# A change to a kernel

A Trainium2 kernel in raw Bass for eight cores. Each change is traced through the code before it is run; then its result is given, and at the end why.

## The inputs

From the reference program:

~~~python
D_MODEL = 1024
BATCH = 4
SEQ = 8192
DEPTH = 1
D_MIX = D_MODEL
D_POOL = D_MIX // 2
D_CONV = D_MIX - D_POOL
POOL_WINDOWS = (2, 4, 8, 16)
N_POOL_GROUPS = len(POOL_WINDOWS)
POOL_GROUP_W = D_POOL // N_POOL_GROUPS
CONV_WIDTH = 31
LN_EPS = 1e-5
DEEPNORM_ALPHA = (2.0 * DEPTH) ** 0.25
DEEPNORM_BETA = (8.0 * DEPTH) ** -0.25
IN_SPLITS = (D_POOL, D_POOL, 2 * D_CONV, D_CONV)
D_IN = sum(IN_SPLITS)
def setup_inputs(seed: int = 0) -> dict:
    key = jax.random.key(seed)
    ks = jax.random.split(key, 20)
    f32 = jnp.float32
    nrm = lambda k, shape, s: (jax.random.normal(k, shape, f32) * s)
    inputs = {
        "x": nrm(ks[0], (BATCH, SEQ, D_MODEL), 1.0),
        "c": nrm(ks[1], (BATCH, D_MODEL), 1.0),
        "w_ada": nrm(ks[2], (D_MODEL, 3 * D_MODEL), 0.5 * D_MODEL ** -0.5),
        "b_ada": nrm(ks[3], (3 * D_MODEL,), 0.01),
        "w_in": nrm(ks[4], (D_MODEL, D_IN), D_MODEL ** -0.5),
        "b_in": nrm(ks[5], (D_IN,), 0.01),
        "w_pool": nrm(ks[6], (N_POOL_GROUPS, POOL_GROUP_W, POOL_GROUP_W), DEEPNORM_BETA * POOL_GROUP_W ** -0.5),
        "b_pool": nrm(ks[7], (N_POOL_GROUPS, POOL_GROUP_W), 0.01),
        "ls_pool": 1.0 + nrm(ks[8], (D_POOL,), 0.02),
        "w_dw": nrm(ks[9], (CONV_WIDTH, 1, D_CONV), CONV_WIDTH ** -0.5),
        "b_dw": nrm(ks[10], (D_CONV,), 0.01),
        "ln_conv_g": 1.0 + nrm(ks[11], (D_CONV,), 0.02),
        "ln_conv_b": nrm(ks[12], (D_CONV,), 0.01),
        "w_pw": nrm(ks[13], (D_CONV, D_CONV), DEEPNORM_BETA * D_CONV ** -0.5),
        "b_pw": nrm(ks[14], (D_CONV,), 0.01),
        "w_out": nrm(ks[15], (D_MIX, D_MODEL), DEEPNORM_BETA * D_MIX ** -0.5),
        "b_out": nrm(ks[16], (D_MODEL,), 0.01),
        "ln_post_g": 1.0 + nrm(ks[17], (D_MODEL,), 0.02),
        "ln_post_b": nrm(ks[18], (D_MODEL,), 0.01),
    }
    return inputs
~~~

## The kernel

This version passes the check below. Parts that the changes do not touch are left out, as marked.

~~~python
import numpy as np
from contextlib import ExitStack
import concourse.bass as bass
import concourse.mybir as mybir
from concourse.bass_utils import run_bass_kernel_spmd
F32 = mybir.dt.float32
BF16 = mybir.dt.bfloat16
AF = mybir.ActivationFunctionType
ALU = mybir.AluOpType
AX = mybir.AxisListType
D = 1024
DIN = 2560
SEQ = 8192
NCORES = 8
TOK = 4096
TT = 512
NSUB = TT // 128
NT = TOK // TT
# ... lines 19 to 29 left out
EPS = 1e-5
POOLW = (2, 4, 8, 16)
C_C, C_BIN, C_BPOOL, C_LS, C_LNG, C_LNB, C_BPW, C_MASK, C_INVC, C_BADA, C_BDW = (
# ... lines 33 to 39 stand in the diff
    "d_win0", "d_win1", "d_win2", "d_win3", "d_win4", "d_wpool", "d_wpw", "d_gpb", "d_wout",
    "d_v8", "d_cn", "d_ht",
# ... lines 42 to 48 stand in the diff
)
def pf_groups():
    order = [("mod", 0, 0)]
    for k in range(NT):
        b = k - 1
        order += [("sig", k, j) for j in range(4)]
        if k == 0:
            order += [("sigh", 0, j) for j in range(4)]
        order += [("a", k, j) for j in range(4)]
        if k == 0:
            order += [("ah", 0, j) for j in range(4)]
# ... lines 60 to 79 stand in the diff
    return order
def freed_by(key):
    kind, k, i = key
    if kind in ("u", "za", "sig", "zb"):
        return kind, 4 * k + i + 1
    if kind in ("uh", "sigh", "gate"):
# ... lines 86 to 101 left out
def build_nc():
    nc = bass.Bass("TRN2", target_bir_lowering=False)
    def din(name, shape):
        return nc.dram_tensor(name, shape, F32, kind="ExternalInput").ap()
# ... lines 106 to 114 left out
    w_out = din("w_out", [D, D])
    y = nc.dram_tensor("y", [TOK, D], F32, kind="ExternalOutput").ap()
    with ExitStack() as es:
        def sb(name, shape, dt):
            return es.enter_context(nc.sbuf_tensor(name, shape, dt))
        def ps(name, shape, dt):
            return es.enter_context(nc.psum_tensor(name, shape, dt))
        S = {n: es.enter_context(nc.semaphore(n)) for n in SEMS}
        colt = sb("colt", [128, NCOL], F32)
        bprow = sb("bprow", [128, D], BF16)
        gpbt = sb("gpbt", [128, 2 * D], F32)
# ... lines 126 to 132 left out
        modcol = sb("modcol", [128, 16], F32)
        zcol = sb("zcol", [128, 16], BF16)
        bmask = sb("bmask", [128, 4], F32)
        win = sb("win", [128, 8, DIN], BF16)
        wout = sb("wout", [128, 8, D], BF16)
        wpw = sb("wpw", [128, 4, 512], BF16)
# ... lines 139 to 147 stand in the diff
        ubuf = sb("ubuf", [128, 4, W], F32)
        scr = [sb("scr%d" % i, [128, W], F32) for i in range(2)]
        vsrc = sb("vsrc", [128, NPH, 4, VW], BF16)
        v8 = sb("v8", [128, 8, 4, VW], BF16)
# ... lines 152 to 165 left out
        yb, ya, szb, sza, pooled, lnv, sig = [av(i) for i in range(7)]
        xnf = xn[:].rearrange("p a b -> p (a b)")
        ybl, yal = [xnf[:, i * 4 * TT:(i + 1) * 4 * TT].rearrange("p (a b) -> p a b", b=TT) for i in range(2)]
        def ybk(k):
# ... lines 170 to 175 stand in the diff
        hTh = pooled[:, 0, 0:8 * HL].rearrange("p (c t) -> p c t", t=HL)
        hsig = pooled[:, 1, 0:4 * HL].rearrange("p (c t) -> p c t", t=HL)
        xnh = pooled[0:HL].rearrange("p a b -> p (a b)")[:, D:2 * D]
        rep = yb.rearrange("p a b -> p (a b)")[:, 0:D].rearrange("p (c n) -> p c n", n=128)
        pF = [ps("pF%d" % i, [128, 512], F32) for i in range(8)]
        pT = [pF[6 + i][:].bitcast(BF16) for i in range(2)]
# ... lines 182 to 186 left out
        before = {}
# ... lines 188 to 190 left out
        def bank(kind, k, i):
            return pF[place[kind, k, i]]
        def col(c, n=1):
            return colt[:, c:c + n]
        def phases(ap):
            return ap.rearrange("p (t q) -> p q t", q=NPH)
        identf = scr[1][:, 0:128]
        blkf = scr[1][:, 128:256].rearrange("p (a b) -> p a b", b=NC16)
        repi = scr[1][:, 256:256 + NC16]
        wtabt = ubuf[:].rearrange("p a b -> p (a b)").bitcast(BF16)[:, 0:32 * ND * NPH]
# ... lines 201 to 215 stand in the diff
            i = n - 4 * (NT - 1)
            if i < 0:
                r = n % NF
# ... lines 219 to 224 left out
        def sp(e):
            def load_x(n):
                xt, _, _, _, _, _, sem, _, last = xslot(n)
                if last is not None:
                    e.wait_ge(S["xn"], last + 1)
                if n == 0:
                    e.dma_start(out=xt[0:HL, :], in_=x[0:HL, :]).then_inc(S[sem], 16)
                else:
                    r0 = HL + (n - 1) * 128
                    e.dma_start(out=xt, in_=x[r0:r0 + 128, :]).then_inc(S[sem], 16)
            def load_f(n):
                ft, _, _, _, _, _, sem, _, st, _ = fslot(n)
                i = n - 4 * (NT - 1)
                if i == 3:
                    e.wait_ge(S["pooled"], 4 * NT)
                elif i >= 0:
                    e.wait_ge(S["xn"], 4 * NT + 1)
                elif n >= NF:
                    e.wait_ge(S[st], 16 * (n // NF))
# ... lines 244 to 247 left out
            def store(n):
                ft, _, _, _, _, _, _, _, st, _ = fslot(n)
                i = n - 4 * (NT - 1)
                if i < 2:
                    e.wait_ge(S["aff"], n + 1)
                    e.dma_start(out=y[n * 128:(n + 1) * 128, :], in_=ft).then_inc(S[st], 16)
                else:
                    for h in range(2):
                        e.wait_ge(S["affd"], 2 * (i - 2) + h + 1)
                        e.dma_start(out=y[n * 128:(n + 1) * 128, h * 512:(h + 1) * 512],
                                    in_=ft[:, h * 512:(h + 1) * 512]).then_inc(S[st], 16)
            def to_phases(k):
# ... lines 260 to 262 left out
                else:
                    e.wait_ge(S["halov"], k)
                    e.wait_ge(S["cv"], 4 * k)
# ... lines 266 to 268 left out
            def transpose_x(k):
                e.wait_ge(S["ip"], 20 * k)
                e.wait_ge(S["xn"], 5 + 4 * k)
                for s in range(NSUB):
                    e.dma_start_transpose(out=hT[:, :, s * 128:(s + 1) * 128],
                                          in_=xn[:, s, :]).then_inc(S["d_ht"], 16)
            def to_channels(k):
                e.wait_ge(S["cnorm"], k + 1)
                for q in range(NPH):
                    e.dma_start(out=cnb[:, q].rearrange("p j t -> p (j t)"),
                                in_=cbf[NC16 * q:NC16 * (q + 1)].rearrange("p (g j) t -> p g (j t)", j=4)
                                ).then_inc(S["d_cn"], 16)
# ... lines 281 to 291 stand in the diff
                    store(4 * (b - 1) + 3)
                if b >= 0:
                    for s in range(4):
# ... lines 295 to 298 left out
                if k == NT - 1:
                    for s in range(3):
                        load_f(4 * k + s)
                if 0 < k < NT - 1:
# ... lines 303 to 308 stand in the diff
                    load_f(4 * k + 3)
                if b >= 0:
                    store(4 * b)
# ... lines 312 to 317 left out
            for r in range(NF):
                e.wait_ge(S["d_st%d" % r], 16 * (NT - 1))
            for r in range(4):
                e.wait_ge(S["d_stl%d" % r], 16 if r < 2 else 32)
        def pe(e):
            def take(kind, k, i):
                if before[kind, k, i] is not None:
                    sem, count = freed_by(before[kind, k, i])
                    e.wait_ge(S[sem], count)
                return bank(kind, k, i)
            def transposes(k, q):
                if q == 0:
                    e.wait_ge(S["xn"], 5 + 4 * k)
# ... lines 331 to 334 left out
                if q >= 2:
                    if k == 0:
                        e.wait_ge(S["htr"], 2 * (q - 1))
                    else:
                        e.wait_ge(S["ht"], 8 * (k - 1) + 2 * (q - 1))
                for c in (2 * q, 2 * q + 1):
                    for s in range(NSUB):
                        ins = e.transpose(
                            out=pT[q % 2][:, (c % 2) * 512 + s * 128:(c % 2) * 512 + (s + 1) * 128],
                            in_=xn[:, s, c * 128:(c + 1) * 128], identity=ident[:])
                ins.then_inc(S["tr"], 1)
            def in_proj(kind, k, i, m):
                if k == 0:
# ... lines 348 to 354 stand in the diff
                                   start=(kc == 0), stop=(kc == 7))
                ins.then_inc(S["ip"], 1)
            def in_proj_halo(kind, i, m):
                e.wait_ge(S["htm"], 16)
# ... lines 359 to 364 left out
            def conv(k, i):
                if i == 0:
                    e.wait_ge(S["d_v8"], 128 * (k + 1))
                if k == 0:
                    e.wait_ge(S["wconv"], 2 * i + 2)
# ... lines 370 to 376 left out
                ins.then_inc(S["cv"], 1)
            def stats(k):
                e.wait_ge(S["cvo"], 4 * k + 4)
                bk = take("st", k, 0)
                for gr in range(32):
                    e.matmul(bk[:, 0:NV], lhsT=blk[:], rhs=cbf[:, gr, :], start=(gr == 0), stop=(gr == 31))
                e.wait_ge(S["csq"], 4 * k + 4)
                for gr in range(32):
                    ins = e.matmul(bk[:, NV:2 * NV], lhsT=blk[:], rhs=csq[:, gr, :],
                                   start=(gr == 0), stop=(gr == 31))
                ins.then_inc(S["st"], 1)
# ... lines 388 to 403 left out
            def out_proj(b, i):
                s, h = i // 2, i % 2
                if i == 0:
                    e.wait_ge(S["yb"], 4 * b + 4)
                    e.wait_ge(S["ya"], 4 * b + 4)
                    if b == 0:
                        e.wait_ge(S["fold"], 8)
                        e.wait_ge(S["bprow"], 2)
                bk = take("op", b, i)
                for kc in range(8):
                    lhs = (yak(b)[:, kc, s * 128:(s + 1) * 128] if kc < 4
                           else ybk(b)[:, kc - 4, s * 128:(s + 1) * 128])
                    e.matmul(bk[:], lhsT=lhs, rhs=wout[:, kc, h * 512:(h + 1) * 512], start=(kc == 0), stop=False)
                e.matmul(bk[:], lhsT=onesbf[:], rhs=bprow[:, h * 512:(h + 1) * 512],
                         start=False, stop=True).then_inc(S["op"], 1)
            e.wait_ge(S["init"], 1)
            e.wait_ge(S["xn"], 1)
# ... lines 421 to 428 left out
            e.wait_ge(S["init"], 5)
            e.matmul(bk[:, 0:16], lhsT=ident[:], rhs=zcol[:], start=True, stop=False)
            for kc in range(8):
                e.wait_ge(S["d_wa%d" % kc], 16)
# ... lines 433 to 435 left out
            ins.then_inc(S["mod"], 1)
            for k in range(NT):
# ... lines 438 to 450 left out
                if k == 1:
                    e.wait_ge(S["rep"], 8)
                    e.wait_ge(S["d_wg"], 16)
                    for h in range(2):
                        bk = take("gate", 0, h)
                        for kc in range(8):
# ... lines 457 to 481 stand in the diff
                        stats(k)
                        for i in range(2, 8):
                            out_proj(b, i)
# ... lines 485 to 496 stand in the diff
                        group_linear(k, g)
                    out_proj(b, 6)
                    out_proj(b, 7)
                    for i in range(8):
                        out_proj(k, i)
        def act(e):
            def norm_x(n):
                xt, _, _, _, rs, nm, _, _, _ = xslot(n)
                np_ = HL if n == 0 else 128
                dst = xnh if n == 0 else xn[:, (n - 1) % 4, :]
                t = (n - 1) // 4
                if t == 1 or t == 2:
                    e.wait_ge(S["tr"], 4 * t)
                elif t > 2:
                    e.wait_ge(S["d_ht"], 64 * (t - 2))
                e.wait_ge(S["l_nm"], n + 1)
                e.activation(out=dst, in_=xt[0:np_, :], func=AF.Identity, bias=nm[0:np_, :],
                             scale=rs[0:np_, :]).then_inc(S["xn"], 1)
            def std_x(n):
                _, _, mv, ve_, _, _, _, _, _ = xslot(n)
                np_ = HL if n == 0 else 128
                e.wait_ge(S["l_mv"], n + 1)
                e.activation(out=ve_[0:np_, :], in_=mv[0:np_, 1:2], func=AF.Sqrt, bias=epst[0:np_, :],
                             scale=1.0).then_inc(S["l_ve"], 1)
            def h_out(k, c):
                e.wait_ge(S["tr"], 4 * k + c // 2 + 1)
                if c == 0:
                    e.wait_ge(S["ip"], 20 * k)
                e.activation(out=hT[:, c, :], in_=pT[(c // 2) % 2][:, (c % 2) * 512:(c % 2 + 1) * 512],
                             func=AF.Identity, bias=modcol[:, c:c + 1],
                             scale=modcol[:, 8 + c:9 + c]).then_inc(S["ht"], 1)
            def modulate(k):
                e.wait_ge(S["d_ht"], 64 * (k - 1))
                for c in range(8):
                    e.activation(out=hT[:, c, :], in_=hT[:, c, :], func=AF.Identity, bias=modcol[:, c:c + 1],
# ... lines 532 to 540 stand in the diff
                if k > 0:
                    e.wait_ge(S["halou"], k)
                e.activation(out=ubuf[:, j, HU:W], in_=bank("u", k, j)[:], func=AF.Identity, bias=col(C_BIN + j),
# ... lines 544 to 548 left out
            def za_out(k, j):
                e.wait_ge(S["ip"], 20 * k + 12 + j + 1)
                if k > 0:
                    e.wait_ge(S["ya"], 4 * (k - 1) + j + 1)
                e.activation(out=sza[:, j, :], in_=bank("za", k, j)[:], func=AF.Silu, bias=col(C_BIN + 4 + j),
                             scale=1.0).then_inc(S["za"], 1)
            def zb_out(k, j):
                e.wait_ge(S["ip"], 20 * k + 16 + j + 1)
                if k > 0:
                    e.wait_ge(S["yb"], 4 * (k - 1) + j + 1)
                e.activation(out=szb[:, j, :], in_=bank("zb", k, j)[:], func=AF.Silu, bias=col(C_BIN + 16 + j),
                             scale=1.0).then_inc(S["zb"], 1)
            def std_c(k):
                e.wait_ge(S["var"], k + 1)
                e.activation(out=ve[:], in_=ve[:], func=AF.Sqrt, bias=epst[:], scale=1.0).then_inc(S["std"], 1)
            def lnv_out(k, j):
                e.wait_ge(S["d_cn"], 128 * (k + 1))
                e.activation(out=lnv[:, j, :].rearrange("p (q t) -> p q t", q=NPH), in_=cnb[:, :, j, :],
                             func=AF.Silu, bias=col(C_LNB + j),
                             scale=col(C_LNG + j)).then_inc(S["lnv"], 1)
            def final(n):
                ft, _, _, _, rs, nm, _, _, _, _ = fslot(n)
                e.wait_ge(S["f_nm"], n + 1)
                e.activation(out=ft, in_=ft, func=AF.Identity, bias=nm, scale=rs).then_inc(S["fin"], 1)
            def std_f(i):
                _, _, mv, ve_, _, _, _, _, _, _ = fslot(4 * (NT - 1) + i)
                e.wait_ge(S["f_mv"], 4 * (NT - 1) + i + 1)
                e.activation(out=ve_, in_=mv[:, 1:2], func=AF.Sqrt, bias=epst[:], scale=1.0).then_inc(S["f_std"], 1)
            e.wait_ge(S["d_cols"], 16)
            e.activation(out=siluc[:], in_=col(C_C, 8), func=AF.Silu).then_inc(S["siluc"], 1)
            e.activation(out=siluc16[:], in_=col(C_C, 8), func=AF.Silu).then_inc(S["siluc"], 1)
            e.wait_ge(S["init"], 4)
# ... lines 581 to 594 left out
            for c in range(8):
                e.wait_ge(S["tr"], c // 2 + 1)
                e.activation(out=hT[:, c, :], in_=pT[(c // 2) % 2][:, (c % 2) * 512:(c % 2 + 1) * 512],
                             func=AF.Identity).then_inc(S["htr"], 1)
            for k in range(NT):
                b = k - 1
                nx = 1 + 4 * (k + 1)
                more = k + 1 < NT
# ... lines 603 to 608 left out
                if k == 0:
                    for j in range(4):
                        e.wait_ge(S["iph"], j + 1)
                        e.activation(out=hsig[:, j, :], in_=bank("sigh", 0, j)[:, 0:HL], func=AF.Sigmoid,
                                     bias=col(C_BIN + 12 + j), scale=1.0).then_inc(S["sigh"], 1)
                if b >= 1:
                    final(4 * (b - 1) + 3)
# ... lines 616 to 621 stand in the diff
                        e.wait_ge(S["iph"], 8 + m + 1)
                        e.activation(out=ubuf[:, m, 0:HU], in_=bank("uh", 0, m)[:, HL - HU:HL], func=AF.Identity,
# ... lines 624 to 670 stand in the diff
            final(4 * (b - 1) + 2)
            final(4 * (b - 1) + 3)
            std_f(0)
            final(4 * b)
# ... lines 675 to 678 left out
        def dve(e):
# ... lines 680 to 685 left out
            def stats_x(n):
                xt, st, mv, _, _, _, sem, cnt, last = xslot(n)
                np_ = HL if n == 0 else 128
                e.wait_ge(S[sem], cnt)
                e.bn_stats(out=st[0:np_, 0, :], in_=xt[0:np_, 0:512])
                chain(e.bn_stats(out=st[0:np_, 1, :], in_=xt[0:np_, 512:1024]))
                if last is not None:
                    e.wait_ge(S["xn"], last + 1)
                chained()
                e.bn_aggr(out=mv[0:np_, :], in_=st[0:np_].rearrange("p a b -> p (a b)")).then_inc(S["l_mv"], 1)
            def nm_x(n):
# ... lines 697 to 701 left out
                e.wait_ge(S["l_mv"], n + 1)
                e.tensor_scalar(out=nm[0:np_, :], in0=mv[0:np_, 0:1], scalar1=rs[0:np_, :], scalar2=-1.0,
                                op0=ALU.mult, op1=ALU.mult).then_inc(S["l_nm"], 1)
            def glu(k, j):
                e.wait_ge(S["ip"], 20 * k + 4 + j + 1)
                e.wait_ge(S["sig"], 4 * k + j + 1)
# ... lines 708 to 714 stand in the diff
                e.wait_ge(S["zb"], 4 * b + mo + 1)
                if 0 < b < NT - 1:
                    e.wait_ge(S["op"], 8 * b)
                e.scalar_tensor_tensor(out=ybk(b)[:, mo, :].rearrange("p (t q) -> p t q", q=NPH),
                                       in0=bank("pw", b, mo)[:].rearrange("p (q t) -> p t q", q=NPH),
                                       scalar=col(C_BPW + mo),
                                       in1=szb[:, mo, :].rearrange("p (t q) -> p t q", q=NPH),
                                       op0=ALU.add, op1=ALU.mult).then_inc(S["yb"], 1)
            def ya_out(k, g):
                e.wait_ge(S["gl"], 4 * k + g + 1)
# ... lines 725 to 730 stand in the diff
                e.wait_ge(S["cv"], 4 * k + i + 1)
                if k > 0:
                    e.wait_ge(S["pw"], 4 * k)
                e.tensor_tensor(out=cbf[:, 8 * i:8 * i + 8, :],
                                in0=bank("cv", k, i)[:].rearrange("p (g t) -> p g t", t=NV),
                                in1=colt[:, C_BDW + 8 * i:C_BDW + 8 * i + 8].unsqueeze(2).broadcast_to([128, 8, NV]),
                                op=ALU.add).then_inc(S["cvo"], 1)
            def pooled_out(k, g):
# ... lines 739 to 746 left out
                if k == 0:
# ... lines 748 to 751 left out
                    chain(e.tensor_tensor(out=tmph[:, 0:16], in0=sums[:, HU:HU + 16],
                                          in1=colt[:, C_INVC + 16 * g:C_INVC + 16 * g + 16], op=ALU.mult))
                    chained()
# ... lines 755 to 760 stand in the diff
                if k > 0:
                    e.wait_ge(S["cnorm"], k)
                chain(e.tensor_copy(out=meansb[:], in_=bk[:, 0:NV]))
# ... lines 764 to 773 left out
                e.tensor_tensor(out=cbf[:], in0=cbf[:],
                                in1=rstd[:].unsqueeze(1).broadcast_to([128, 32, NV]),
                                op=ALU.mult).then_inc(S["cnorm"], 1)
            def residual(b, i):
                n, h = 4 * b + i // 2, i % 2
                ft, st, mv, _, _, _, sem, cnt, _, last = fslot(n)
                half = ft[:, h * 512:(h + 1) * 512]
                e.wait_ge(S["op"], 8 * b + i + 1)
                e.wait_ge(S[sem], cnt)
                e.scalar_tensor_tensor(out=half, in0=half, scalar=ALPHA, in1=bank("op", b, i)[:],
                                       op0=ALU.mult, op1=ALU.add).then_inc(S["opev"], 1)
                e.wait_ge(S["opev"], 8 * b + i + 1)
                ins = e.bn_stats(out=st[:, h, :], in_=half)
                if h == 1:
                    chain(ins)
                    chained()
                    if last is not None:
                        e.wait_ge(S["fin"], last + 1)
                    e.bn_aggr(out=mv, in_=st.rearrange("p a b -> p (a b)")).then_inc(S["f_mv"], 1)
# ... lines 793 to 819 left out
                    e.tensor_tensor(out=gate[:, h * 512:(h + 1) * 512], in0=bank("gate", 0, h)[:],
                                    in1=gate[:, h * 512:(h + 1) * 512], op=ALU.add).then_inc(S["gate"], 1)
# ... lines 822 to 827 left out
            def fold(kc):
                if kc == 0:
                    e.wait_ge(S["d_wout"], 16 * 8)
                e.scalar_tensor_tensor(out=wout[:, kc, :], in0=wout[:, kc, :],
                                       scalar=col(C_LS + kc) if kc < 4 else 1.0,
                                       in1=gate, op0=ALU.mult, op1=ALU.mult).then_inc(S["fold"], 1)
            e.wait_ge(S["identf"], 4)
            e.tensor_copy(out=ident[:], in_=identf).then_inc(S["init"], 1)
# ... lines 836 to 839 left out
            e.tensor_copy(out=blk[:].rearrange("p (a b) -> p a b", b=NC16), in_=blkf).then_inc(S["init"], 1)
# ... lines 841 to 870 left out
            e.tensor_tensor(out=modcol[:], in0=bank("mod", 0, 0)[:, 0:16], in1=col(C_BADA, 16),
                            op=ALU.add).then_inc(S["modcol"], 1)
            e.wait_ge(S["modcol"], 1)
            e.tensor_scalar(out=modcol[:, 8:16], in0=modcol[:, 8:16], scalar1=1.0, scalar2=None,
                            op0=ALU.add).then_inc(S["modcol"], 1)
            e.wait_ge(S["modcol"], 2)
            e.wait_ge(S["htr"], 8)
            for c in range(8):
                e.tensor_scalar(out=hT[:, c, :], in0=hT[:, c, :], scalar1=modcol[:, 8 + c:9 + c],
                                scalar2=modcol[:, c:c + 1], op0=ALU.mult, op1=ALU.add).then_inc(S["htm"], 1)
            e.wait_ge(S["hth"], 8)
            for c in range(8):
                e.tensor_scalar(out=hTh[:, c, :], in0=hTh[:, c, :], scalar1=modcol[:, 8 + c:9 + c],
                                scalar2=modcol[:, c:c + 1], op0=ALU.mult, op1=ALU.add).then_inc(S["htm"], 1)
            e.wait_ge(S["siluc"], 1)
            e.wait_ge(S["init"], 6)
            for c in range(8):
                e.tensor_scalar(out=rep[:, c, :], in0=onesbf[:], scalar1=siluc[:, c:c + 1], scalar2=None,
                                op0=ALU.mult).then_inc(S["rep"], 1)
            conv_weights(6)
            conv_weights(7)
            for k in range(NT):
                b = k - 1
                nx = 1 + 4 * (k + 1)
                more = k + 1 < NT
# ... lines 896 to 902 left out
                if k == 0:
                    for j in range(4):
# ... lines 905 to 908 left out
                        chain(e.scalar_tensor_tensor(out=tmph[:], in0=bank("ah", 0, j)[:, 0:HL],
                                                     scalar=col(C_BIN + 8 + j), in1=hsig[:, j, :],
                                                     op0=ALU.add, op1=ALU.mult))
# ... lines 912 to 959 stand in the diff
                    for g in range(4):
                        ya_out(k, g)
                    residual(b, 6)
                    residual(b, 7)
                    residual(k, 0)
                    residual(k, 1)
                    residual(k, 2)
                    rs_last(0)
                    residual(k, 3)
                    residual(k, 4)
# ... lines 970 to 978 stand in the diff
                    last_plus_b(3)
        def pool(e):
# ... lines 981 to 986 left out
            def rs_x(n):
                _, _, mv, ve_, rs, nm, _, _, _ = xslot(n)
                e.wait_ge(S["l_mv"], n + 1)
                chain(e.tensor_scalar(out=ve_, in0=mv[:, 1:2], scalar1=EPS, scalar2=None, op0=ALU.add))
                chained()
                chain(e.tensor_tensor(out=rs, in0=ve_, in1=nhalf[:], op=ALU.pow))
                chained()
                e.tensor_scalar(out=nm, in0=mv[:, 0:1], scalar1=rs, scalar2=-1.0,
                                op0=ALU.mult, op1=ALU.mult).then_inc(S["l_nm"], 1)
            def rs_f(n):
                _, _, mv, ve_, rs, nm, _, _, _, _ = fslot(n)
                e.wait_ge(S["f_mv"], n + 1)
                chain(e.tensor_scalar(out=ve_, in0=mv[:, 1:2], scalar1=EPS, scalar2=None, op0=ALU.add))
                chained()
                e.tensor_tensor(out=rs, in0=ve_, in1=nhalf[:], op=ALU.pow).then_inc(S["f_rs"], 1)
                e.wait_ge(S["f_rs"], n + 1)
                e.tensor_scalar(out=nm, in0=mv[:, 0:1], scalar1=rs, scalar2=-1.0,
                                op0=ALU.mult, op1=ALU.mult).then_inc(S["f_nm"], 1)
# ... lines 1005 to 1031 left out
            def affine(n):
                ft = fslot(n)[0]
                if n == 0:
                    e.wait_ge(S["d_gpb"], 16)
                e.wait_ge(S["fin"], n + 1)
                chain(e.tensor_tensor(out=ft, in0=ft, in1=gpbt[:, 0:D], op=ALU.mult))
                chained()
                e.tensor_tensor(out=ft, in0=ft, in1=gpbt[:, D:2 * D], op=ALU.add).then_inc(S["aff"], 1)
            e.dma_start(out=wtabt, in_=wtab[:, :]).then_inc(S["d_wtab"], 16)
            for kc in range(8):
                e.dma_start(out=wa[kc], in_=w_ada[kc * 128:(kc + 1) * 128, 0:2048]).then_inc(S["d_wa%d" % kc], 16)
# ... lines 1043 to 1054 left out
            for g in (3, 2, 0, 1, 4):
                if g == 1:
                    for n in range(5, 8):
                        xt, _, _, _, _, _, sem, _, last = xslot(n)
                        e.wait_ge(S["xn"], last + 1)
# ... lines 1060 to 1063 left out
                            ).then_inc(S["d_win%d" % g], 16)
            e.dma_start(out=wpw[:], in_=w_pw.rearrange("(k p) n -> p k n", p=128)).then_inc(S["d_wpw"], 16)
            e.dma_start(out=wpool[:], in_=w_pool.rearrange("g c d -> c g d")).then_inc(S["d_wpool"], 16)
# ... lines 1067 to 1072 stand in the diff
                more = k + 1 < NT
                if b >= 1:
                    rs_f(4 * (b - 1) + 3)
                if more:
                    if k == 0:
                        e.wait_ge(S["init"], 4)
# ... lines 1079 to 1081 left out
                if more:
                    rs_x(nx + 1)
                if b >= 1:
                    affine(4 * (b - 1) + 3)
                if k == 0:
# ... lines 1087 to 1123 stand in the diff
        with nc.Block() as block:
            block.tensor(pe)
            block.scalar(act)
# ... lines 1127 to 1187 left out
~~~

## The check

Each version is built for the chip and then run in the instruction-level simulator with its race detector on. The run must end, and the outputs must be finite and agree with the reference within bounds. A version can fail by a data race, a semaphore race, a deadlock, NaN or inf, wrong values, a read of memory that it has not written, or a refusal by the build. The simulator fills memory that was never written with NaN and refuses most reads of bytes that still belong to an earlier tile.

## Change 1, to the kernel above

~~~diff
--- before.py
+++ after.py
@@ -33,7 +33,7 @@
     0, 8, 28, 32, 36, 40, 44, 48, 49, 113, 129)
 NCOL = 129 + 32
 SEMS = (
-    "d_cols", "d_brow", "d_bout", "d_xin0", "d_xin1", "d_xin2", "d_xf0", "d_xf1", "d_xs0", "d_xs1", "d_xs2",
+    "d_cols", "d_brow", "d_bout", "d_xin0", "d_xin1", "d_xin2", "d_xf0", "d_xf1", "d_x8", "d_xs0", "d_xs1", "d_xs2",
     "d_l0", "d_l1", "d_l2", "d_l3", "d_stl0", "d_stl1", "d_stl2", "d_stl3",
     "d_f0", "d_f1", "d_f2", "d_f3", "d_st0", "d_st1", "d_st2", "d_st3",
     "d_wtab", "d_wa0", "d_wa1", "d_wa2", "d_wa3", "d_wa4", "d_wa5", "d_wa6", "d_wa7", "d_wg",
@@ -42,7 +42,7 @@
     "trh", "tr", "mod", "gmod", "iph", "ip", "cv", "st", "pw", "gl", "op",
     "siluc", "l_ve", "xn", "hth", "htr", "ht", "uh", "u", "za", "sigh", "sig", "zb",
     "csq", "std", "lnv", "f_std", "fin",
-    "init", "bzero", "repi", "wconv", "bmask", "modcol", "rep", "gate", "bprow", "fold", "htm", "l_mv", "l_nm",
+    "init", "bzero", "repi", "wconv", "bmask", "modcol", "rep", "gate", "bprow", "fold", "htm", "htv", "l_mv", "l_nm",
     "pooled", "cvo", "var", "rstd", "cnorm", "vh", "v", "yb", "ya", "opev", "f_mv", "f_nm", "timesg", "affd",
     "dchain",
     "identf", "halou", "halov", "wsum", "f_rs", "aff", "pchain",
@@ -60,20 +60,24 @@
             order += [("uh", 0, j) for j in range(4)]
         if k == 1:
             order += [("gate", 0, 0), ("gate", 0, 1)]
+        if k == 1:
+            order += [("u", k, j) for j in range(4)]
         if k > 0:
             order += [("pw", b, j) for j in range(4)] + [("gl", b, j) for j in range(4)]
+        if k != 1:
+            order += [("u", k, j) for j in range(4)]
         if k < NT - 1:
-            order += [(kind, k, j) for kind in ("u", "za", "zb", "cv") for j in range(4)]
+            order += [(kind, k, j) for kind in ("za", "zb", "cv") for j in range(4)]
             if k > 0:
                 order += [("op", b, 0), ("op", b, 1)]
             order += [("st", k, 0)]
             if k > 0:
                 order += [("op", b, i) for i in range(2, 8)]
         else:
-            order += [(kind, k, j) for kind in ("u", "cv", "za") for j in range(4)]
-            order += [("st", k, 0)]
-            order += [("zb", k, j) for j in range(4)]
-            order += [("op", b, i) for i in range(6)]
+            order += [("cv", k, j) for j in range(4)]
+            order += [("op", b, 0), ("op", b, 1), ("st", k, 0)]
+            order += [(kind, k, j) for kind in ("za", "zb") for j in range(4)]
+            order += [("op", b, i) for i in range(2, 6)]
             order += [("pw", k, j) for j in range(4)] + [("gl", k, j) for j in range(4)]
             order += [("op", b, 6), ("op", b, 7)]
             order += [("op", k, i) for i in range(8)]
@@ -139,9 +143,9 @@
         wpool = sb("wpool", [128, 4, 128], BF16)
         wconv = sb("wconv", [128, 32, ND, 128], BF16)
         xin = [sb("xin%d" % i, [128, D], F32) for i in range(3)]
-        lstat = sb("lstat", [128, 3, 17], F32)
-        lst = [lstat[:, i, 0:12].rearrange("p (a b) -> p a b", b=6) for i in range(3)]
-        lmv, lve, lrs, lnm = [[lstat[:, i, c:c + n] for i in range(3)]
+        lstat = sb("lstat", [128, 4, 17], F32)
+        lst = [lstat[:, i, 0:12].rearrange("p (a b) -> p a b", b=6) for i in range(4)]
+        lmv, lve, lrs, lnm = [[lstat[:, i, c:c + n] for i in range(4)]
                               for c, n in ((12, 2), (14, 1), (15, 1), (16, 1))]
         xn = sb("xn", [128, NSUB, D], BF16)
         hT = sb("hT", [128, 8, TT], BF16)
@@ -170,6 +174,8 @@
             return yb if k < NT - 1 else ybl
         def yak(k):
             return ya if k < NT - 1 else yal
+        def sigk(k):
+            return ya if k == 1 else sig
         cbf = arena[:, 5, :].rearrange("p (g t) -> p g t", t=NV)
         csq = arena[:, 6, :].rearrange("p (g t) -> p g t", t=NV)
         cnb = arena[:, 6, :].rearrange("p (q j t) -> p q j t", q=NPH, j=4)
@@ -201,15 +207,18 @@
         wof = wout[:].rearrange("p a b -> p (a b)")
         wa = [wof[:, i * 2048:(i + 1) * 2048] for i in range(4)] + [arena[:, i, :] for i in range(4)]
         wg = fball[:].rearrange("p a b -> p (a b)").bitcast(BF16).rearrange("p (c n) -> p c n", n=D)
+        x8 = gpbt[:, D:2 * D]
         gate = gpbt[:, 0:D]
         boutst = gpbt[0:1, D:2 * D]
         def xslot(n):
             if n in (3, 4):
                 r = n - 3
                 return fbuf[r], fst[r], fmv[r], fve[r], frs[r], fnm[r], "d_xf%d" % r, 16, None
-            m = n if n < 3 else n - 2
+            if n == 8:
+                return x8, lst[3], lmv[3], lve[3], lrs[3], lnm[3], "d_x8", 16, None
+            m = n if n < 3 else n - 2 if n < 8 else n - 3
             r = m % 3
-            last = None if m < 3 else n - 5 if m < 6 else n - 3
+            last = None if m < 3 else n - 5 if m < 6 else n - 4 if m < 9 else n - 3
             sem, cnt = ("d_xs%d" % r, 16) if m // 3 == 1 else ("d_xin%d" % r, 16 * max(1, m // 3))
             return xin[r][:], lst[r], lmv[r], lve[r], lrs[r], lnm[r], sem, cnt, last
         def fslot(n):
@@ -281,11 +290,13 @@
             e.dma_start(out=colt[:], in_=cols[:, :]).then_inc(S["d_cols"], 16)
             for n in range(5):
                 load_x(n)
+            e.wait_ge(S["d_win3"], 16)
+            load_x(8)
             for k in range(NT):
                 b = k - 1
                 nx = 1 + 4 * (k + 1)
                 to_phases(k)
-                if k + 1 < NT:
+                if 0 < k < NT - 1:
                     load_x(nx + 3)
                 if b >= 1:
                     store(4 * (b - 1) + 2)
@@ -303,6 +314,7 @@
                     transpose_x(k + 1)
                 if k == 0:
                     e.dma_start(out=gate, in_=rows[0:1, :].broadcast_to([128, D])).then_inc(S["d_brow"], 16)
+                    e.wait_ge(S["xn"], 9)
                     e.dma_start(out=boutst, in_=rows[1:2, :]).then_inc(S["d_bout"], 16)
                 to_channels(k)
                 if k == NT - 1:
@@ -348,7 +360,8 @@
                     e.wait_ge(S["htm"], 8)
                     e.wait_ge(S["d_win%d" % (m // 4)], 16)
                 else:
-                    e.wait_ge(S["ht"], 8 * k)
+                    e.wait_ge(S["htv"], 2)
+                    e.wait_ge(S["ht"], 8 * k - 2)
                 bk = take(kind, k, i)
                 for kc in range(8):
                     ins = e.matmul(bk[:], lhsT=win[:, kc, m * 128:(m + 1) * 128], rhs=hT[:, kc, :],
@@ -457,25 +470,29 @@
                             ins = e.matmul(bk[:], lhsT=rep[:, kc, :], rhs=wg[:, kc, h * 512:(h + 1) * 512],
                                            start=(kc == 0), stop=(kc == 7))
                         ins.then_inc(S["gmod"], 1)
+                    for j in range(4):
+                        in_proj("u", k, j, j)
                 if k > 0:
                     pointwise(b)
                     for g in range(4):
                         group_linear(b, g)
-                for j in range(4):
-                    in_proj("u", k, j, j)
+                if k != 1:
+                    for j in range(4):
+                        in_proj("u", k, j, j)
                 if k < NT - 1:
                     for j in range(4):
                         in_proj("za", k, j, 4 + j)
+                    if k == 0:
+                        transposes(1, 0)
+                        transposes(1, 1)
                     for j in range(4):
                         in_proj("zb", k, j, 16 + j)
                     for i in range(4):
                         conv(k, i)
                     if k == 0:
-                        transposes(1, 0)
-                        transposes(1, 1)
-                        stats(k)
                         transposes(1, 2)
                         transposes(1, 3)
+                        stats(k)
                     else:
                         out_proj(b, 0)
                         out_proj(b, 1)
@@ -485,12 +502,14 @@
                 else:
                     for i in range(4):
                         conv(k, i)
+                    out_proj(b, 0)
+                    out_proj(b, 1)
+                    stats(k)
                     for j in range(4):
                         in_proj("za", k, j, 4 + j)
-                    stats(k)
                     for j in range(4):
                         in_proj("zb", k, j, 16 + j)
-                    for i in range(6):
+                    for i in range(2, 6):
                         out_proj(b, i)
                     pointwise(k)
                     for g in range(4):
@@ -532,9 +551,9 @@
                                  scale=modcol[:, 8 + c:9 + c]).then_inc(S["ht"], 1)
             def sig_out(k, j):
                 e.wait_ge(S["ip"], 20 * k + j + 1)
-                if k > 0:
+                if k > 1:
                     e.wait_ge(S["lnv"], 4 * k)
-                e.activation(out=sig[:, j, :], in_=bank("sig", k, j)[:], func=AF.Sigmoid, bias=col(C_BIN + 12 + j),
+                e.activation(out=sigk(k)[:, j, :], in_=bank("sig", k, j)[:], func=AF.Sigmoid, bias=col(C_BIN + 12 + j),
                              scale=1.0).then_inc(S["sig"], 1)
             def u_out(k, j):
                 e.wait_ge(S["ip"], 20 * k + 8 + j + 1)
@@ -616,6 +635,9 @@
                 if more and k > 0:
                     norm_x(nx)
                     norm_x(nx + 1)
+                if k == 1:
+                    for j in range(4):
+                        lnv_out(b, j)
                 if k == 0:
                     e.wait_ge(S["bmask"], 1)
                     for m in range(4):
@@ -624,47 +646,51 @@
                                      bias=bmask[:, m:m + 1], scale=col(C_MASK)).then_inc(S["uh"], 1)
                     norm_x(nx)
                 u_out(k, 0)
-                if more:
+                if more and k != 1:
                     norm_x(nx + 1 if k == 0 else nx + 2)
                 u_out(k, 1)
                 u_out(k, 2)
                 u_out(k, 3)
                 if k == 0:
                     norm_x(nx + 2)
+                    norm_x(nx + 3)
+                if k == 1:
+                    norm_x(nx + 2)
                 if more:
                     za_out(k, 0)
                     za_out(k, 1)
-                    norm_x(nx + 3)
+                    if k > 0:
+                        norm_x(nx + 3)
                     za_out(k, 2)
                     za_out(k, 3)
                     for j in range(4):
                         zb_out(k, j)
+                    if k == 0:
+                        for c in range(4):
+                            h_out(k + 1, c)
                     for i in range(4):
                         square(k, i)
                     if k == 0:
-                        for c in range(4):
-                            h_out(k + 1, c)
+                        h_out(k + 1, 4)
+                        h_out(k + 1, 5)
                         std_c(k)
-                        for c in range(4, 8):
-                            h_out(k + 1, c)
                     else:
                         modulate(k + 1)
                         std_c(k)
                         final(4 * b)
-                    for j in range(4):
-                        lnv_out(k, j)
+                        for j in range(4):
+                            lnv_out(k, j)
                 else:
                     for i in range(4):
                         square(k, i)
+                    std_c(k)
+                    final(4 * b)
                     for j in range(4):
                         za_out(k, j)
-                    zb_out(k, 0)
-                    std_c(k)
-                    for j in range(1, 4):
+                    for j in range(4):
                         zb_out(k, j)
                     for j in range(4):
                         lnv_out(k, j)
-                    final(4 * b)
                 if b >= 0:
                     final(4 * b + 1)
             b = NT - 1
@@ -708,7 +734,7 @@
                 if k > 0:
                     e.wait_ge(S["halov"], k)
                 e.scalar_tensor_tensor(out=vsrc[:, :, j, NH:VW], in0=phases(bank("a", k, j)[:]),
-                                       scalar=col(C_BIN + 8 + j), in1=phases(sig[:, j, :]),
+                                       scalar=col(C_BIN + 8 + j), in1=phases(sigk(k)[:, j, :]),
                                        op0=ALU.add, op1=ALU.mult).then_inc(S["v"], 1)
             def yb_out(b, mo):
                 e.wait_ge(S["pw"], 4 * b + mo + 1)
@@ -725,6 +751,8 @@
                 e.wait_ge(S["za"], 4 * k + g + 1)
                 if 0 < k < NT - 1:
                     e.wait_ge(S["op"], 8 * k)
+                if k == 0:
+                    e.wait_ge(S["v"], 8)
                 e.scalar_tensor_tensor(out=yak(k)[:, g, :], in0=bank("gl", k, g)[:], scalar=col(C_BPOOL + g),
                                        in1=sza[:, g, :], op0=ALU.add, op1=ALU.mult).then_inc(S["ya"], 1)
             def conv_out(k, i):
@@ -755,6 +783,12 @@
                     ins = e.tensor_tensor(out=pooled[:, g, 0:16], in0=tmph[:, 0:16],
                                           in1=ubuf[:, g, HU:HU + 16], op=ALU.subtract)
                 ins.then_inc(S["pooled"], 1)
+            def h_out(c):
+                e.wait_ge(S["tr"], 4 + c // 2 + 1)
+                e.wait_ge(S["ip"], 20)
+                e.tensor_scalar(out=hT[:, c, :], in0=pT[(c // 2) % 2][:, (c % 2) * 512:(c % 2 + 1) * 512],
+                                scalar1=modcol[:, 8 + c:9 + c], scalar2=modcol[:, c:c + 1],
+                                op0=ALU.mult, op1=ALU.add).then_inc(S["htv"], 1)
             def conv_norm(k):
                 bk = bank("st", k, 0)
                 e.wait_ge(S["st"], k + 1)
@@ -912,48 +946,62 @@
                         chained()
                         e.tensor_scalar(out=vsrc[:, :, j, 0:NH], in0=phases(tmph[:]), scalar1=col(C_MASK),
                                         scalar2=None, op0=ALU.mult).then_inc(S["vh"], 1)
-                    stats_x(nx)
-                    stats_x(nx + 1)
+                    for n in range(nx, nx + 4):
+                        stats_x(n)
+                    pooled_out(k, 0)
+                    pooled_out(k, 1)
+                    pooled_out(k, 2)
+                    conv_out(k, 0)
+                    conv_out(k, 1)
+                    pooled_out(k, 3)
+                    conv_out(k, 2)
+                    conv_out(k, 3)
+                    h_out(6)
+                    h_out(7)
+                    conv_norm(k)
+                    continue
                 if k == 1:
                     gate_row()
-                if b >= 0:
-                    for mo in range(4):
-                        yb_out(b, mo)
-                    for g in range(4):
-                        ya_out(b, g)
+                for mo in range(4):
+                    yb_out(b, mo)
+                for g in range(4):
+                    ya_out(b, g)
                 if more:
                     stats_x(nx + 2)
-                    if k > 0:
-                        stats_x(nx + 3)
-                pooled_out(k, 0)
-                pooled_out(k, 1)
-                if k == 0:
+                    if k == 1:
+                        for kc in range(4):
+                            fold(kc)
                     stats_x(nx + 3)
-                if k == 1:
-                    for kc in range(4):
-                        fold(kc)
-                pooled_out(k, 2)
-                if k == 1:
-                    for kc in range(4, 8):
-                        fold(kc)
-                if not more:
-                    for i in range(4):
-                        conv_out(k, i)
-                pooled_out(k, 3)
-                if more:
-                    for i in range(4):
-                        conv_out(k, i)
-                    if k > 0:
-                        residual(b, 0)
-                        residual(b, 1)
-                conv_norm(k)
-                if k == 0:
-                    continue
-                if more:
+                    pooled_out(k, 0)
+                    if k == 1:
+                        fold(4)
+                        fold(5)
+                    pooled_out(k, 1)
+                    if k == 1:
+                        fold(6)
+                        fold(7)
+                    conv_out(k, 0)
+                    conv_out(k, 1)
+                    pooled_out(k, 2)
+                    conv_out(k, 2)
+                    conv_out(k, 3)
+                    residual(b, 0)
+                    pooled_out(k, 3)
+                    residual(b, 1)
+                    conv_norm(k)
                     for i in range(2, 8):
                         residual(b, i)
                 else:
-                    for i in range(6):
+                    for i in range(4):
+                        conv_out(k, i)
+                    residual(b, 0)
+                    residual(b, 1)
+                    pooled_out(k, 0)
+                    conv_norm(k)
+                    pooled_out(k, 1)
+                    pooled_out(k, 2)
+                    pooled_out(k, 3)
+                    for i in range(2, 6):
                         residual(b, i)
                     for mo in range(4):
                         yb_out(k, mo)
@@ -970,9 +1018,9 @@
                     rs_last(1)
                     residual(k, 5)
                     last_times_g(2)
-                    residual(k, 6)
                     rs_last(2)
                     last_plus_b(2)
+                    residual(k, 6)
                     residual(k, 7)
                     last_times_g(3)
                     rs_last(3)
@@ -1067,6 +1115,9 @@
             e.wait_ge(S["xn"], 5)
             e.dma_start(out=wg, in_=w_ada[:, 2048:3072].rearrange("(k p) n -> p k n", p=128)
                         ).then_inc(S["d_wg"], 16)
+            e.wait_ge(S["mod"], 1)
+            for kc in range(8):
+                e.dma_start(out=wout[:, kc, :], in_=w_out[kc * 128:(kc + 1) * 128, :]).then_inc(S["d_wout"], 16)
             for k in range(NT):
                 b = k - 1
                 nx = 1 + 4 * (k + 1)
@@ -1087,37 +1138,36 @@
                     e.wait_ge(S["uh"], 4)
                     e.wait_ge(S["wconv"], 8)
                     rs_x(nx + 2)
+                    rs_x(nx + 3)
                 window_sums(k, 0)
                 if more and k > 0:
                     rs_x(nx + 2)
                     rs_x(nx + 3)
                 window_sums(k, 1)
+                if not more:
+                    rs_f(4 * b)
+                    affine(4 * b)
                 window_sums(k, 2)
-                if k == 0:
-                    rs_x(nx + 3)
                 window_sums(k, 3)
                 if more:
                     halo_u(k + 1)
                     halo_v(k + 1)
-                if k == 0:
-                    e.wait_ge(S["mod"], 1)
-                    e.wait_ge(S["d_cn"], 128)
-                    for kc in range(8):
-                        e.dma_start(out=wout[:, kc, :],
-                                    in_=w_out[kc * 128:(kc + 1) * 128, :]).then_inc(S["d_wout"], 16)
                 if k == 1:
                     e.wait_ge(S["fold"], 8)
                     e.wait_ge(S["bprow"], 2)
                     e.dma_start(out=gpbt[:], in_=gpb[:, :]).then_inc(S["d_gpb"], 16)
-                if b >= 0:
+                if b >= 0 and more:
                     rs_f(4 * b)
                     rs_f(4 * b + 1)
                     affine(4 * b)
                     rs_f(4 * b + 2)
                     affine(4 * b + 1)
             b = NT - 1
+            rs_f(4 * (b - 1) + 1)
+            affine(4 * (b - 1) + 1)
+            rs_f(4 * (b - 1) + 2)
+            affine(4 * (b - 1) + 2)
             rs_f(4 * (b - 1) + 3)
-            affine(4 * (b - 1) + 2)
             affine(4 * (b - 1) + 3)
             affine(4 * b)
             affine(4 * b + 1)
~~~

### Trace

1. Hunks in order.
- Semaphores `d_x8` and `htv` are added.
- `pf_groups`: u precedes pw/gl at k=1; the last tile becomes cv, op0-1, st, za, zb, op2-5.
- `lstat` goes from 3 to 4 slots.
- `sigk(1)` is `ya`.
- `x8` is `gpbt[:, D:2D]`; `xslot` gets n=8 and new `last` values.
- SP: early `load_x(8)`; `boutst` waits on xn 9.
- PE: `in_proj` waits become htv 2 and ht 8k-2; u(1), transposes(1,·) and the last tile are reordered.
- ACT: lnv(0) is deferred to k=1; h_out keeps c 0-5; norms move.
- DVE: h_out(6), h_out(7), a `v` 8 wait, reordered loops.
- Pool: wout loads move before the loop; rs_f/affine are shifted.

2. `xslot` arithmetic. n=9 gives m=6, r=0, last=5; n=5 was m=3, r=0. n=10 and 11 give last 6 and 7 in slots 1 and 2. n=12 gives m=9, r=0, last=9. Counts on `d_xin0`: m=0 is 16, m=6 is 32, m=9 is 48, while m=3..5 use `d_xs`. Every reuse names the true previous tenant, and n=8 has its own stats slot 3. The numbers agree.

3. Who else uses the bytes of `x8`? `boutst` is row 0 of the same columns, loaded after xn 9, which is norm_x(8), itself after stats_x(8) through l_mv and l_nm. The whole-`gpbt` load waits on fold 8 and bprow 2, later still. `gate` is the other half. The `d_win3` wait on SP needs Pool's first `w_in` load, and that loop's printed group waits start only at g == 1. This closes.

4. Does xn 9 arrive? DVE runs stats_x(5..8) before pooled_out. Pool does rs_x(7), rs_x(8) before window_sums. ACT does norm_x(5), u_out(0,0), norm_x(6), the remaining u_outs, norm_x(7), norm_x(8), then za_out. PE reaches transposes(1,0) after za(0), and nothing on that chain needs zb. norm_x(5..8) waits on tr 4, given by tile 0. No cycle.

5. Tile 1 transposes. q=2 waits on ht 2, q=3 on ht 4. ACT h_out c 0-3 sit after zb_out, giving ht 4; squares follow, then c 4 and 5, giving ht 6. DVE h_out(6) waits on tr 4+3+1=8 and ip 20. DVE reads pT[1] while ACT c 4,5 read pT[0], so the banks differ. Totals: ht is 6 for tile 1, 14 after modulate(2); 8k-2 gives 6 and 14. htv 2 covers the other two columns. Are the DVE operands legal? One PSUM input, fp32 column scalars, bf16 SBUF output: the PSUM page permits such a read.

6. Do transposes(1,0) placed before zb(0) hit a bank of tile 0? `place` and the waits at 331-334 are left out; the printed lines show no clash. For tile 1, every matmul follows ht 6 and htv 2, so banks 6 and 7 are read out first.

7. stats(0) now follows transposes(1,3). That needs ht 4, from ACT before the squares. stats needs csq 4, from squares before h_out(1,4). DVE h_out(6,7) needs only tr 8 and ip 20, then conv_norm(0) needs st 1. The order is acyclic.

8. `sigk(1)` = `ya`. The old contents, `wa[5]`, were read by the mod matmuls, which complete before ip reaches 21. glu(1,j) reads `ya`; ya_out(0) waits on v 8 = 4·1+4, the last such glu. cnb in arena 6 stays intact until lnv_out(0), and square(1) waits on cvo from conv_out(1), which waits on pw 4, itself after lnv 4. sig_out(2) waits on lnv 8. Closed.

9. u(1) now precedes group_linear(0), so PE no longer carries the pooled ordering to u_out(1) through group_linear's wait. Can u_out(1,3) overwrite `ubuf` while pooled_out(0,3) reads it? u_out waits on halou 1, whose body is left out. However, ACT earlier ran square(0,3), which needs csq's input cvo 4, and lnv_out(0), which waits on d_cn 128, from to_channels after cnorm 1. DVE issues pooled_out(0,3) before conv_out(0,2), conv_out(0,3) and conv_norm(0). The PSUM page calls the VectorE queue strict FIFO, and conv_norm has its own internal waits on later results. The read precedes the write.

10. Bank rotation at k=1, with eight banks from tile 1: u0 follows sig2, pw0 follows a2, pw2 follows gate0, gl0 follows u0. gl therefore needs u_out(1), which needs halou 1 from pool's k=0 end and lnv_out(0), from d_cn of tile 0. Neither waits on PE's pw(0). DVE runs gate_row before yb_out, as pw2 needs. No cycle.

11. wout loads: `mod` 1 means every `wa` read is done, so `wout` may be overwritten. Pool has already waited on xn 5; mod needs the wa DMAs, init and siluc16, none shown coming from pool's loop. fold(0) waits on d_wout 128. Dropping `d_cn` 128 frees no reader of `wout`.

12. A middle tile, k=3: ACT norms are 17, 18, 19, 20 in order; load_x(20) waits on its last tenant. DVE residual(b,0) falls before pooled_out(k,3); PE out_proj(b,0) follows conv and needs yb, ya and, through `take`, its bank drained. Pool's rs_x(nx+2), rs_x(nx+3) need stats_x done before pooled_out(0). Fine.

13. Last tile, k=7, b=6. Pool does rs_f(24), affine(24) after window_sums(7,1). affine waits on fin 25; ACT final(24) follows std_c(7), which waits on var, from conv_norm after pooled_out(7,0). That needs window_sums(7,0), already issued. residual(6,0) and (6,1) precede it and give f_mv 25. Of DVE's pooled_out calls, only pooled_out(1..3) wait for pool beyond that point. Closed.

14. Tail counts. After the loop pool does rs_f(25), affine(25), 26, 27, in step with ACT final(25), (26), (27). Could DVE's rs_last(0) raise f_nm early? std_f(0) on ACT follows final(27), so the shared count stays ordered provided rs_last uses f_std; its body is left out. Banks: zb1 follows op(6,0), zb3 follows st, gl0 follows op(6,2), each emptied by DVE before it waits for gl. The moved residual(7,6) needs op(7,6), whose bank was op(6,6). last_plus_b(2) does not need it.

15. Space grows by 68 bytes per partition and two semaphores. No fault is met. The riskiest access is u_out(1) over `ubuf`, closed by lnv_out's `d_cn` 128 wait through cnorm; the unseen bank placement leaves some doubt. The forecast is a pass.

Verdict before the run: it passes the check (chance of passing: 77 in 100).

### Result

The version passed the check. It also gave the right result on a Trainium2 chip.

## Why change 1 passed

A near version deadlocked:

~~~text
DeadlockException: Deadlock detected!
simulate(): machine quiescent with 5 timeline(s) still parked — deadlock:
  Core 0: PE waits for ACT, ACT waits for PL, PL waits for DVE, DVE waits for PE.
  Core 0: PE is stuck at I-1027 (EventSemaphore, just before kernel.py:416): u (Sem168) is 5 and must be >= 6. ACT I-5121 (Activation, kernel.py:562) would add 1, but comes 4 instructions after I-5117, where ACT is stuck; 26 more instructions would add to it.
[cut]
~~~

From that version to this one:

~~~diff
--- before.py
+++ after.py
@@ -647,5 +647,5 @@
                     norm_x(nx)
                 u_out(k, 0)
-                if more:
+                if more and k != 1:
                     norm_x(nx + 1 if k == 0 else nx + 2)
                 u_out(k, 1)
@@ -655,4 +655,6 @@
                     norm_x(nx + 2)
                     norm_x(nx + 3)
+                if k == 1:
+                    norm_x(nx + 2)
                 if more:
                     za_out(k, 0)
~~~

The place most easily broken is tile 1. There the change issues `in_proj("u", k, j, j)` before `pointwise(b)` and `group_linear(b, g)`, so a later bank can have to wait for `u_out`. DVE runs `stats_x(nx + 2)`, `stats_x(11)`, only after every `yb_out` and `ya_out` of tile 0.

The near version had `norm_x(11)` between `u_out(1, 0)` and `u_out(1, 1)`. Its wait `e.wait_ge(S["l_nm"], n + 1)` needs 12, from Pool's `rs_x(11)`, which needs `stats_x(11)`. The message has u at 5 with PE needing 6: `freed_by` gives 4·1+1+1 = 6 for u(1,1). The activation four instructions after the stuck one fits: `norm_x`'s activation, the `ip` wait, the `halou` wait, then `u_out(1, 1)`. PE is likely at `group_linear(0, 1)`; DVE likely at `ya_out`. The bank placement is not printed.

This version guards the first call with `if more and k != 1` and runs `norm_x(nx + 2)` after `u_out(k, 3)`. All four u banks can then be drained without `stats_x(11)`. The rule comes from the code: ACT must not wait, ahead of a drain that PE needs, for work that DVE does after PE's result. For k above 1, PE still issues u after pw and gl. The chip run agreed too.

The trace in hindsight. The forecast was right. Step 10 came nearest: it saw that "gl therefore needs u_out(1)" and found no cycle, but it listed only halou and `lnv_out(0)` ahead of the drains and never placed `norm_x(11)`, the call that decides the near version. Its reason is therefore incomplete.

Steps 6, 10 and 14 rested on the unprinted bank placement, step 9 on the unprinted bodies of `square` and the halo copy, and step 14 also on `rs_last`. The pass settles those doubts for the simulator's run: no deadlock, race or wrong value arose. The chip's right result is one run.

To carry over. When matmul groups are reordered over rotating PSUM banks, list every wait the draining engine meets between the drains, and check that none depends on work another engine does only after the matmul waiting for that bank.
